# A change to a kernel

A Trainium2 kernel in raw Bass. Each change is traced through the code before it is run; then its result is given, and at the end why.

## The inputs

From the reference program:

~~~python
D_MODEL = 1024
BATCH = 1
SEQ = 256
DEPTH = 2
PLE_DIM = 256
N_EVEN = (DEPTH + 1) // 2
N_ODD = DEPTH // 2
D_FF = 2816
NORM_EPS = 1e-6
LN_EPS = 1e-5
GM_CHUNK = 128
GM_HEADS = 8
GM_HEAD_DIM = 128
GM_WIDTH = GM_HEADS * GM_HEAD_DIM
SSD_HEAD_DIM = 64
SSD_HEADS = 16
SSD_INNER = SSD_HEADS * SSD_HEAD_DIM
SSD_GROUPS = 2
SSD_STATE = 128
SSD_CONV = 4
SSD_CHUNK = 128
SSD_CONV_CH = SSD_INNER + 2 * SSD_GROUPS * SSD_STATE
HYB_IN = 2 * GM_WIDTH + SSD_INNER + SSD_CONV_CH + SSD_HEADS
HYB_OUT = GM_WIDTH + SSD_INNER
MLA_HEADS = 16
MLA_NOPE = 128
MLA_ROPE = 64
MLA_V = 128
MLA_Q_LORA = 256
MLA_KV_LORA = 128
MLA_QK = MLA_NOPE + MLA_ROPE
MLA_IN = MLA_Q_LORA + MLA_KV_LORA + MLA_ROPE
ROPE_BASE = 10000.0
ATTN_BLOCK = 128
kernel_name = "hybrid_gmlp_ssd_mla_macaron"
~~~

The reference program's inputs, by name, type and shape:

~~~text
x: float32 [1, 256, 1024]
p: float32 [2, 1, 256, 256]
positions: int32 [1, 256]
ffn1_pre_g: float32 [2, 1024]
ffn1_w_in: float32 [2, 1024, 5632]
ffn1_w_down: float32 [2, 2816, 1024]
ffn1_post_g: float32 [2, 1024]
mix_pre_g: float32 [2, 1024]
mix_post_g: float32 [2, 1024]
ffn2_pre_g: float32 [2, 1024]
ffn2_w_in: float32 [2, 1024, 5632]
ffn2_w_down: float32 [2, 2816, 1024]
ffn2_post_g: float32 [2, 1024]
ple_pre_g: float32 [2, 1024]
ple_w_gate: float32 [2, 1024, 1024]
ple_w_proj: float32 [2, 256, 1024]
ple_post_g: float32 [2, 1024]
hyb_w_in: float32 [1, 1024, 4624]
gm_ln_g: float32 [1, 1024]
gm_ln_b: float32 [1, 1024]
gm_w_s: float32 [1, 8, 128, 128]
gm_b_s: float32 [1, 8, 128]
ssd_conv_w: float32 [1, 4, 1536]
ssd_conv_b: float32 [1, 1536]
ssd_dt_bias: float32 [1, 16]
ssd_a_log: float32 [1, 16]
ssd_d: float32 [1, 16]
ssd_norm_g: float32 [1, 1024]
hyb_w_out: float32 [1, 2048, 1024]
mla_w_in: float32 [1, 1024, 448]
mla_q_norm_g: float32 [1, 256]
mla_kv_norm_g: float32 [1, 128]
mla_w_uq: float32 [1, 256, 3072]
mla_w_ukv: float32 [1, 128, 4096]
mla_w_out: float32 [1, 2048, 1024]
~~~

## The kernel

This version passes the check below. Parts that the changes do not touch are left out, as marked.

~~~python
from contextlib import ExitStack
import numpy as np
import concourse.bass as bass
from concourse import mybir
D = 1024
SEQ = 256
P = 128
D_FF = 2816
PLE = 256
BANK = 512
UNIT = 2048
RING = 3
KT = D // P
# ... lines 14 to 27 left out
STAGES = [("ffn", 0), ("hyb", 0), ("ffn", 1), ("ple", 0), ("ffn", 2), ("mla", 0), ("ffn", 3), ("ple", 1)]
N_UNITS = {"ffn": FFN_UNITS, "hyb": 26, "ple": 5, "mla": 15}
def hybrid_trunk(nc, stages, a, out):
# ... lines 31 to 35 left out
    for s, (kind, _) in enumerate(stages):
        first[s] = n_units
        n_units += N_UNITS[kind]
    NS = len(stages)
    ctx = ExitStack()
    with ctx:
        base = 16512
        at = [base]
        def place(name, shape, dt=f32, offset=None):
            size = int(np.prod(shape[1:])) * (2 if dt == bf16 else 4)
            if offset is None:
                offset = at[0]
                at[0] += (size + 31) // 32 * 32
            return nc.alloc_sbuf_tensor_at(name, shape, dt, offset=offset)
        raw = place("raw", [P, RING, UNIT])
        WH = place("WH", [P, RING, UNIT], f32r)
        WL = place("WL", [P, RING, UNIT], f32r)
        x_at = at[0]
        XH = place("XH", [P, KT, SEQ], f32r)
        XL = place("XL", [P, KT, SEQ], f32r)
        c_at = at[0]
        CH = place("CH", [P, 16, SEQ], f32r)
# ... lines 58 to 64 stand in the diff
        ident = place("ident", [P, P])
        zeros = place("zeros", [P, BANK], bf16)
        stat = place("stat", [P, 128])
        nhalf = place("nhalf", [P, 8])
        tri = place("tri", [P, P])
        cmask = place("cmask", [P, 2 * P])
        cosT = place("cosT", [P, 2, ROPE // 2])
        sinT = place("sinT", [P, 2, ROPE // 2])
        mark = place("mark", [P, 8])
# ... lines 74 to 81 left out
        gsb = place("gsb", [P, 2, D], offset=s_at + 8192)
        p_raw = place("p_raw", [P, 2, SEQ], offset=c_at + 8192)
        p_hi = place("p_hi", [P, 2, SEQ], f32r, offset=c_at + 8192 + 2048)
        p_lo = place("p_lo", [P, 2, SEQ], f32r, offset=c_at + 8192 + 4096)
        PS = ctx.enter_context(nc.psum_tensor("PS", [P, 8, BANK], f32))
        A, B, C, T = 0, 1, 2, 3
        def acc(t):
            return PS[:, 4 + 2 * t:6 + 2 * t, :]
        sems = {}
        def sem(name):
# ... lines 92 to 100 stand in the diff
        def link(eng, name, ins):
            chains[name] += 1
            ins.then_inc(sem(name), 1)
            eng.wait_ge(sem(name), chains[name])
        def unit_at(n, k, step):
            return n if k is None else k * step + n
        def load_unit(sp, n, k=None, step=0):
            if n >= RING:
                sp.wait_ge(sem("w_hi"), unit_at(n - RING + 1, k, step))
                sp.wait_ge(sem("w_lo"), unit_at(n - RING + 1, k, step))
            if k is None:
                src = a["stream"][n, :, :]
            else:
                src = a["stream"][bass.ds(k * step + n, 1), :, :].rearrange("a p n -> (a p) n")
            sp.dma_start(raw[:, n % RING, :], src).then_inc(sem(f"raw{n % RING}"), 16)
        def split_hi(act, n, k=None, step=0):
# ... lines 117 to 120 left out
            if n >= RING:
                act.wait_ge(sem("w_used"), unit_at(n - RING + 1, k, step))
            act.activation(WH[:, n % RING, :], raw[:, n % RING, :], ACT.Copy).then_inc(sem("w_hi"), 1)
        def split_lo(dve, n, k=None, step=0):
            if n >= n_units:
                return
            dve.wait_ge(sem("w_hi"), unit_at(n + 1, k, step))
            dve.tensor_tensor(WL[:, n % RING, :], raw[:, n % RING, :], WH[:, n % RING, :],
                              ALU.subtract).then_inc(sem("w_lo"), 1)
        def split_lo_half(eng, n, part):
            eng.wait_ge(sem("w_hi"), n + 1)
            cols = slice(part * UNIT // 2, (part + 1) * UNIT // 2)
            return eng.tensor_tensor(WL[:, n % RING, cols], raw[:, n % RING, cols], WH[:, n % RING, cols], ALU.subtract)
# ... lines 134 to 146 left out
        def tok(t):
            return slice(t * P, (t + 1) * P)
        by_pool = {first[s] + 1: s for s in range(1, NS)}
        def split_done(pe, n, k=None, step=0):
            if k is None and n in by_pool:
                pe.wait_ge(sem("w_lo_pool"), 2 * by_pool[n])
                pe.wait_ge(sem("w_lo_half"), by_pool[n])
            else:
                pe.wait_ge(sem("w_lo"), unit_at(n + 1, k, step))
# ... lines 156 to 161 left out
        def wide(pe, n, t, bank, xh, xl, kt, start, stop, done=None, k=None, step=0, middle=None):
            split_done(pe, n, k, step)
            wh = whole(WH, n).rearrange("p (k n) -> p k n", k=2)
            wl = whole(WL, n).rearrange("p (k n) -> p k n", k=2)
            for c in range(2):
                if c and middle is not None:
                    middle()
                for q in range(2):
                    ins = product(pe, PS[:, bank + c, :], xh[:, kt + q, tok(t)], xl[:, kt + q, tok(t)],
                                  wh[:, q, c * BANK:(c + 1) * BANK], wl[:, q, c * BANK:(c + 1) * BANK],
                                  start and q == 0, stop and q == 1)
                if (t, c) == (1, 1):
                    ins.then_inc(sem("w_used"), 1)
                elif done:
                    ins.then_inc(sem(done), 1)
        def col(s, t, what):
            c = (2 * s + t) * 8 + what
            return stat[:, c:c + 1]
        SQ, RS = 0, 1
        POST_RS, POST_SQ = 2, 3
        def post_factor(s):
            return 0.5 if stages[s][0] == "ffn" else 1.0
        def half(a_):
            return slice(a_ * BANK, (a_ + 1) * BANK)
# ... lines 186 to 192 stand in the diff
        def post_square(act, s, t):
            for b in range(2):
                if stages[s][0] == "ple":
                    ple_sigmoid(act, s, t, b)
            for b in range(2):
                src, ready, value = source(s, t, b)
                act.wait_ge(ready, value)
                act.activation(junk[:, t, half(b)], src, ACT.Square, scale=1.0 / 32 / post_factor(s),
                               accum_out=col(s, t, POST_SQ + b)).then_inc(sem("post_sq"), 1)
        def h_ready(eng, s, t, b=1):
            if s:
                eng.wait_ge(sem("h_new"), 4 * (s - 1) + 2 * t + b + 1)
            else:
                eng.wait_ge(sem(f"x_loaded{t}"), 16)
        def pre_square(act, s, t):
            h_ready(act, s, t)
            act.activation(junk[:, t, :], h[:, t, :], ACT.Square, scale=1.0 / 32, accum_out=col(s, t, SQ))\
               .then_inc(sem("pre_sq"), 1)
        def inverse_rms(pool, s, t):
            pool.wait_ge(sem("pre_sq"), 2 * s + t + 1)
            link(pool, "pool_chain", pool.tensor_scalar(col(s, t, RS), col(s, t, SQ), 1.0, EPS, ALU.mult, ALU.add))
            pool.tensor_tensor(col(s, t, RS), col(s, t, RS), nhalf[:, 0:1], ALU.pow).then_inc(sem("pre_rs"), 1)
        def gained(dve, s, t, b):
            src, ready, value = source(s, t, b)
            dve.wait_ge(ready, value)
# ... lines 218 to 224 stand in the diff
                                                        EPS / post_factor(s) ** 2, ALU.add, ALU.add))
            pool.tensor_tensor(col(s, t, POST_RS), col(s, t, POST_RS), nhalf[:, 0:1], ALU.pow)\
# ... lines 227 to 264 stand in the diff
            if s + 1 < NS:
                return lambda: transpose_x(pe, s + 1, 0)
        def x_there(pe, s, t, a_):
            pe.wait_ge(sem("x_lo"), 4 * s + 2 * t + a_ + 1)
        def x_half(tile, t, a_):
# ... lines 270 to 280 stand in the diff
                   .then_inc(sem("x_lo"), 1)
        def load_table(act, func):
            act.activation(mark[:, 4:5], nhalf[:, 0:1], func)
        def boundary_act(act, s, split_to):
            m = first[s] if s < NS else n_units
            if s:
                post_square(act, s - 1, 0)
            if s == NS:
                post_square(act, s - 1, 1)
                return
            if s:
                split_to(m + 1)
            x_high(act, s, 0)
            split_to(m + 1)
            if s:
                post_square(act, s - 1, 1)
            pre_square(act, s, 0)
            split_to(m + 3 if stages[s][0] == "ple" else m + 2)
            if stages[s][0] == "mla":
                return
            x_high(act, s, 1)
            pre_square(act, s, 1)
            if stages[s][0] == "ffn":
                if s == 0:
                    act.wait_ge(sem("consts"), 1)
# ... lines 306 to 327 stand in the diff
        def boundary_pool(pool, s):
            if s:
                post_inverse_rms(pool, s - 1, 0)
                if s < NS:
                    for n in (first[s], first[s] + 1):
                        split_lo_half(pool, n, 0).then_inc(sem("w_lo_pool"), 1)
                post_inverse_rms(pool, s - 1, 1)
            if s == NS:
                return
            for t in range(1 if stages[s][0] == "mla" else 2):
                inverse_rms(pool, s, t)
        def load_gains(pool, s):
# ... lines 340 to 348 stand in the diff
                return v if k is None else k * 2 + v
            def n1(d=0):
                v = 6 * f + c + 1 - d
                return v if k is None else k + v
            start = c == 0 and k is None
            width = CHUNK // 2 if half else CHUNK
            units = 1 if half else 2
            per = KT // units
            pairs = [(j, t) for j in range(2 * units) for t in range(2)]
            for j, t in lagged(range(4)) if start else pairs:
                up, part = j // units, j % units
# ... lines 360 to 365 left out
                if start and not up:
                    x_there(pe, s, t, part)
                if up and part == 0 and t == 0 and not start:
                    pe.wait_ge(sem("h_lo"), n1(1))
                if up and part == 0 and t == 1:
                    pe.wait_ge(sem("silu"), n2(0))
                bank = (C, A)[t] if up else (A, B)[t]
                for q in range(per):
                    if start and (j, t, q) == (1, 0, per - 1):
                        transpose_x(pe, s, 1, (0,))
                    kt = part * per + q
                    ins = product(pe, PS[:, bank, 0:width], XH[:, kt, tok(t)], XL[:, kt, tok(t)],
                                  wh[:, q, :], wl[:, q, :], kt == 0, kt == KT - 1)
                if t == 1:
                    ins.then_inc(sem("w_used"), 1)
                elif part == units - 1:
                    ins.then_inc(sem("up" if up else "gate"), 1)
            return n2, n1
        def ffn_down_pe(pe, g, j, t, k=None):
            wide(pe, g + j, t, 4 + 2 * t, HH, HL, 2 * j, False, False, None, k, 6)
        def ffn_transpose_pe(pe, n2, kts=4):
            for t in range(2):
                pe.wait_ge(sem("acted"), n2(t))
# ... lines 389 to 392 left out
            ins.then_inc(sem("h_tr"), 1)
        def ffn_pe(pe, s):
            f, u = stages[s][1], first[s]
# ... lines 396 to 406 left out
            n2, n1 = ffn_chunk_pe(pe, f, s, g, FULL, half=True)
# ... lines 408 to 411 left out
            pe.wait_ge(sem("h_lo"), n1())
            wide(pe, g + 4, 0, 4, TH, TL, 0, False, True, "out_done")
            ffn_down_pe(pe, g + 2, 1, 1)
            wide(pe, g + 4, 1, 6, TH, TL, 0, False, True, "out_done", middle=next_x(pe, s))
        def ffn_product_done(eng, name, f, c, t, n, k):
            if t == 0:
                eng.wait_ge(sem(name), unit_at(6 * f + c + 1, k, 1))
            else:
                eng.wait_ge(sem("w_used"), unit_at(n + 1, k, 6))
        def ffn_silu(act, s, f, c, n, k=None, width=CHUNK):
            for t in range(2):
                v = 12 * f + 2 * c + t + 1
                ffn_product_done(act, "gate", f, c, t, n, k)
                if c == 0:
                    act.wait_ge(sem("pre_rs"), 2 * s + t + 1)
                if v > 2:
                    act.wait_ge(sem("acted"), v - 2 if k is None else k * 2 + (v - 2))
                act.activation(sg[:, t, 0:width], PS[:, (A, B)[t], 0:width], ACT.Silu, scale=col(s, t, RS))\
                   .then_inc(sem("silu"), 1)
# ... lines 431 to 434 left out
        def ffn_high(act, f, c, k=None, kts=4, high=HH):
            v = 6 * f + c + 1
            act.wait_ge(sem("h_tr"), v if k is None else k + v)
            act.activation(h_tile(high, kts), h_bank(kts), ACT.Copy).then_inc(sem("h_hi"), 1)
        def ffn_low(dve, f, c, k=None, kts=4, high=HH, low=HL):
            v = 6 * f + c + 1
            dve.wait_ge(sem("h_hi"), v if k is None else k + v)
            dve.tensor_tensor(h_tile(low, kts), h_bank(kts), h_tile(high, kts), ALU.subtract)\
               .then_inc(sem("h_lo"), 1)
        def ffn_mult(dve, s, f, c, n, k=None, width=CHUNK):
            for t in range(2):
                ffn_product_done(dve, "up", f, c, t, n, k)
                if c == 0:
                    dve.wait_ge(sem("silu"), 12 * f + t + 1)
                if t == 0 and 6 * f + c > 0:
                    w = 6 * f + c
                    dve.wait_ge(sem("h_tr"), w if k is None else k + w)
                dve.scalar_tensor_tensor(act_h[:, t, 0:width], PS[:, (C, A)[t], 0:width], col(s, t, RS),
                                         sg[:, t, 0:width], ALU.mult, ALU.mult).then_inc(sem("acted"), 1)
        def ffn_act(act, s, done, split_to):
            f, u = stages[s][1], first[s]
# ... lines 456 to 474 left out
            if s + 1 < NS and stages[s + 1][0] == "ple":
                act.wait_ge(sem("p_loaded"), 16 * (stages[s + 1][1] + 1))
                act.activation(p_hi[:, :, :], p_raw[:, :, :], ACT.Copy).then_inc(sem("p_hi"), 1)
            ffn_high(act, f, FULL, kts=2, high=TH)
            split_to(g + 5)
        def ffn_dve(dve, s, done, split_to):
            f, u = stages[s][1], first[s]
# ... lines 482 to 500 left out
            if s + 1 < NS and stages[s + 1][0] == "ple":
                dve.wait_ge(sem("p_hi"), stages[s + 1][1] + 1)
                dve.tensor_tensor(p_lo[:, :, :], p_raw[:, :, :], p_hi[:, :, :], ALU.subtract)\
                   .then_inc(sem("p_lo"), 1)
            ffn_low(dve, f, FULL, kts=2, high=TH, low=TL)
        def ffn_pool(pool, s):
            if s + 1 < NS and stages[s + 1][0] == "hyb":
                hyb_early(pool)
            if s + 1 < NS and stages[s + 1][0] == "mla":
                h_ready(pool, s, 1)
                mla_early(pool)
            if s + 1 < NS and stages[s + 1][0] == "ple":
                h_ready(pool, s, 1)
                pool.dma_start(p_raw[:, :, :], a["p_t"][stages[s + 1][1]].rearrange("(k p) n -> p k n", p=P))\
                    .then_inc(sem("p_loaded"), 16)
# ... lines 516 to 526 stand in the diff
                     middle=(lambda: transpose_x(pe, s, 1)) if (j, t) == (0, 0) else None)
        def ple_sigmoid(act, s, t, b):
            i, n = stages[s][1], 2 * t + b
            if n < 3:
                act.wait_ge(sem("ple_gate"), 3 * i + n + 1)
            else:
                act.wait_ge(sem("w_used"), first[s] + 5)
            act.wait_ge(sem("pre_rs"), 2 * s + t + 1)
            act.activation(gsb[:, t, half(b)], PS[:, n, :], ACT.Sigmoid, scale=col(s, t, RS)).then_inc(sem("ple_sig"), 1)
# ... lines 536 to 542 stand in the diff
            load_table(act, ACT.Sigmoid)
        def ple_dve(dve, s, done, split_to):
            split_to(first[s] + 4)
        for name in ("p_loaded", "p_hi", "p_lo", "ple_gate", "ple_sig"):
            sem(name)
        XBC, Z, V, UU = (0, 1, 2), (3, 4), (5, 6), (7, 8)
# ... lines 549 to 568 left out
        vt = hn
        gm_g = place("gm_g", [P, GM_W], offset=c_at)
        gm_b = place("gm_b", [P, GM_W], offset=c_at + 4096)
        dt_w = place("dt_w", [P, KT, HEADS], offset=c_at + 16384)
        dt_hi = place("dt_hi", [P, KT, HEADS], f32r, offset=c_at + 16384 + 512)
        dt_lo = place("dt_lo", [P, KT, HEADS], f32r, offset=c_at + 16384 + 1024)
# ... lines 575 to 585 left out
        CW, CB, BS = smc(0, 48), smc(48, 12), smc(60, 8)
# ... lines 587 to 604 left out
        def per_head(ap, n, width):
            return ap.unsqueeze(2).broadcast_to([P, n, width])
# ... lines 607 to 612 left out
        def hyb_pe(pe, s):
            u = first[s]
            def gemm(idx, parts=(0, 1)):
# ... lines 616 to 618 left out
                for j, t in order:
# ... lines 620 to 627 left out
                    for q in range(4):
                        if (idx, j, t, q) == (0, 1, 0, 3):
                            transpose_x(pe, s, 1, (0,))
                        kt = 4 * j + q
                        ins = product(pe, PS[:, PAIR[idx] + t, :], XH[:, kt, tok(t)], XL[:, kt, tok(t)],
                                      wh[:, q, :], wl[:, q, :], kt == 0, kt == KT - 1)
                    if t == 1:
                        ins.then_inc(sem("w_used"), 1)
# ... lines 636 to 654 left out
            def cumulated(t, g):
# ... lines 656 to 663 left out
                for r in range(GH):
                    c = t * HEADS + g * GH + r
                    ins = pe.matmul(PS[:, CT + r // 4, (r % 4) * P:(r % 4 + 1) * P],
                                    DA[:, c:c + 1].broadcast_to([P, P]), tri[:, :], start=True, stop=True)
# ... lines 668 to 692 left out
            def transpose_out(src, t, done):
                for q in range(8):
                    ins = pe.transpose(PS[:, CT + q // 4, (q % 4) * P:(q % 4 + 1) * P],
                                       src[:, t, q * P:(q + 1) * P], ident[:, :])
                ins.then_inc(sem(done), 1)
            def out_unit(j, t):
# ... lines 699 to 703 left out
                wide(pe, u + 18 + j, t, 4 + 2 * t, CH, CL, 2 * j, j == 0, j == 7, "out_done" if j == 7 else None,
# ... lines 705 to 714 left out
            for kt in range(KT):
                ins = product(pe, PS[0:HEADS, P1, 0:SEQ], dt_hi[:, kt, :], dt_lo[:, kt, :], XH[:, kt, :], XL[:, kt, :],
                              kt == 0, kt == KT - 1)
# ... lines 718 to 720 left out
            for t in range(2):
                ins = pe.transpose(PS[:, P1, t * HEADS:(t + 1) * HEADS], dtT[:, tok(t)], ident[0:HEADS, 0:HEADS])
# ... lines 723 to 728 left out
            pe.matmul(PS[:, C, 32:48], tri[:, P - 1:P].broadcast_to([P, P]), DA[:, 0:HEADS], start=True, stop=True)\
# ... lines 730 to 791 left out
        def hyb_act(act, s, done, split_to):
            u = first[s]
            def evacuate(idx):
                act.wait_ge(sem("w_used"), u + 2 * idx + 2)
                if idx in XBC:
                    if idx:
                        act.wait_ge(sem("hy_trx"), idx)
                    dst, f = xt[:, :, :], ACT.Copy
# ... lines 800 to 807 left out
                if idx == 0:
                    act.wait_ge(sem("pre_rs"), 2 * s + 2)
                for t in range(2):
                    ins = act.activation(dst[:, t, :], PS[:, PAIR[idx] + t, :], f, scale=col(s, t, RS))
                ins.then_inc(sem("hy_ev"), 1)
            def first_tap(j):
# ... lines 814 to 818 left out
                for q in range(4):
                    c = 4 * j + q
                    ins = act.activation(ca[:, q, :], cx[:, c, 0:SEQ], ACT.Identity, bias=CB[:, c:c + 1],
                                         scale=CW[:, 4 * c:4 * c + 1])
# ... lines 823 to 829 left out
            def copy_xs(t):
                act.wait_ge(sem("hy_back"), t + 1)
                act.activation(xs[:, t, :], flat_pair(CT), ACT.Copy).then_inc(sem("hy_xs"), 1)
            def out_high(t, base, tr, hi):
                act.wait_ge(sem(tr), t + 1)
                act.activation(CH[:, base:base + 8, tok(t)],
                               pair(CT).rearrange("p a (k n) -> p (a k) n", n=P), ACT.Copy).then_inc(sem(hi), 1)
            split_to(u + 2)
            act.wait_ge(sem("hy_dtw"), 16)
            act.activation(dt_hi[:, :, :], dt_w[:, :, :], ACT.Copy).then_inc(sem("hy_dth"), 1)
# ... lines 840 to 877 left out
            act.activation(Btok[:, :], PS[:, C, 0:2 * P], ACT.Copy).then_inc(sem("hy_bt"), 1)
# ... lines 879 to 896 left out
            act.activation(stT[:, :, :], pair(CT), ACT.Copy).then_inc(sem("hy_stv"), 1)
# ... lines 898 to 902 left out
        def hyb_dve(dve, s, done, split_to):
# ... lines 904 to 924 left out
            def segment(t, g):
# ... lines 926 to 932 left out
                chain(dve.tensor_tensor(Eg[:, g, :, :], flat_pair(CT).rearrange("p (h l) -> p h l", h=GH),
                                        per_head(ACS[:, c:c + GH], GH, P), ALU.subtract))
                dve.tensor_scalar(Eg[:, g, :, :], Eg[:, g, :, :], 0.0, None, ALU.min).then_inc(sem("hy_seg"), 1)
            def weigh(t, g):
                n = 2 * t + g
                dve.wait_ge(sem("hy_exp"), n + 1)
                dve.tensor_tensor(Eg[:, g, :, :], Eg[:, g, :, :],
                                  cbm[:, n, :].unsqueeze(1).broadcast_to([P, GH, P]), ALU.mult)\
# ... lines 941 to 953 left out
            def normalise(c):
                dve.wait_ge(sem("hy_mv"), c + 1)
                dve.wait_ge(sem("hy_rv"), c + 1)
                for r in range(8):
                    v = vt[:, c, r * P:(r + 1) * P]
                    ins = dve.tensor_scalar(v, v, MV[:, 2 * r:2 * r + 1], RV[:, r:r + 1], ALU.subtract, ALU.mult)
# ... lines 960 to 970 left out
            def out_low(t, base, hi, lo):
                dve.wait_ge(sem(hi), t + 1)
                dve.tensor_tensor(CL[:, base:base + 8, tok(t)], pair(CT).rearrange("p a (k n) -> p (a k) n", n=P),
                                  CH[:, base:base + 8, tok(t)], ALU.subtract).then_inc(sem(lo), 1)
# ... lines 975 to 986 left out
            dve.tensor_tensor(dt_lo[:, :, :], dt_w[:, :, :], dt_hi[:, :, :], ALU.subtract).then_inc(sem("hy_dtl"), 1)
# ... lines 988 to 1003 left out
            dve.wait_ge(sem("pre_rs"), 2 * s + 2)
# ... lines 1005 to 1031 left out
            dve.tensor_tensor(DTE, ACS[:, 32:48], ACS[:, 0:HEADS], ALU.subtract).then_inc(sem("hy_dea"), 1)
# ... lines 1033 to 1045 left out
            dve.tensor_tensor(cbm[:, :, :], PS[:, T, :].rearrange("p (n l) -> p n l", l=P),
                              tri[:, :].unsqueeze(1).broadcast_to([P, 4, P]), ALU.mult).then_inc(sem("hy_cbm"), 1)
# ... lines 1048 to 1089 left out
        def hyb_early(pool):
            pool.dma_start(dt_w[:, :, :], a["dt_w"]).then_inc(sem("hy_dtw"), 16)
            pool.dma_start(sm[:, 0:68], a["hy_cols"]).then_inc(sem("hy_small"), 16)
            pool.dma_start(sm[:, 68:116], a["hy_rows"].partition_broadcast(P)).then_inc(sem("hy_small"), 16)
# ... lines 1094 to 1097 left out
        def hyb_pool(pool, s):
# ... lines 1099 to 1101 left out
            pool.dma_start(gm_g[:, :], a["gm_g"].partition_broadcast(P)).then_inc(sem("hy_gm"), 16)
            pool.dma_start(gm_b[:, :], a["gm_b"].partition_broadcast(P)).then_inc(sem("hy_gm"), 16)
# ... lines 1104 to 1119 left out
            pool.wait_ge(sem("w_used"), first[s] + 18)
            pool.dma_start(ng[:, :], a["ssd_g"].partition_broadcast(P)).then_inc(sem("hy_ng"), 16)
# ... lines 1122 to 1146 left out
        LSQ, LRS = msm[:, 0:4], msm[:, 4:8]
# ... lines 1148 to 1163 left out
        def piece_emptied(pe, n):
            for m in range(n - 1, -1, -1):
                if PIECES[m][0] == PIECES[n][0]:
                    who = PIECES[m][1]
                    pe.wait_ge(sem(DONE[who]), sum(PIECES[i][1] == who for i in range(m + 1)))
                    return
        def piece_ready(eng, s, n):
            if PIECES[n][2] is None:
                eng.wait_ge(sem("ml_X"), sum(PIECES[i][2] is None for i in range(n + 1)))
            else:
                eng.wait_ge(sem("w_used"), first[s] + PIECES[n][2] + 1)
        def piece_filled(ins, n):
            ins.then_inc(sem("ml_X" if PIECES[n][2] is None else "w_used"), 1)
        def mla_pe(pe, s):
# ... lines 1178 to 1183 left out
            for j, t in lagged(range(2)):
# ... lines 1185 to 1190 left out
                for q in range(4):
# ... lines 1192 to 1195 left out
                    kt = 4 * j + q
                    ins = product(pe, PS[:, 2 * t, 0:448], XH[:, kt, tok(t)], XL[:, kt, tok(t)],
                                  wh[:, q, 0:448], wl[:, q, 0:448], kt == 0, kt == KT - 1)
                if t == 1:
                    ins.then_inc(sem("w_used"), 1)
                elif j == 1:
                    ins.then_inc(sem("ml_in"), 1)
            def rope_queries(t):
# ... lines 1204 to 1208 left out
                for c in range(2):
                    for q in range(2):
                        ins = product(pe, PS[:, PIECES[n][0][c], :], cTH[:, q, tok(t)], cTL[:, q, tok(t)],
# ... lines 1212 to 1214 left out
            def values(t, part):
# ... lines 1216 to 1218 left out
                for c in range(2):
                    cols = slice((2 * part + c) * BANK, (2 * part + c + 1) * BANK)
                    ins = product(pe, PS[:, PIECES[n][0][c], :], cTH[:, 2, tok(t)], cTL[:, 2, tok(t)],
# ... lines 1222 to 1258 left out
            def scores(hd):
# ... lines 1260 to 1262 left out
                for t in range(2):
                    n = (t + 1) * P
                    dst = PS[:, hd % 2, t * P:t * P + n]
                    pe.matmul(dst, qT[:, hd, tok(t)], kT[:, hd, 0:n], start=True, stop=False)
                    ins = pe.matmul(dst, qrT[lo:lo + 64, hd // 2, tok(t)], krT[lo:lo + 64, 0:n], start=False, stop=True)
# ... lines 1268 to 1284 left out
            def out_unit(j, t):
                pe.wait_ge(sem("ml_Olo"), j + 1)
                wide(pe, u + 7 + j, t, 4 + 2 * t, CH, CL, 2 * j, j == 0, j == 7, "out_done" if j == 7 else None,
                     middle=next_x(pe, s) if (j, t) == (7, 1) else None)
            def wait_emptied(upto):
                pe.wait_ge(sem("ml_XA"), sum(who == "act" for _, who, _ in PIECES[:upto + 1]))
                pe.wait_ge(sem("ml_XD"), sum(who == "dve" for _, who, _ in PIECES[:upto + 1]))
# ... lines 1292 to 1330 left out
        def mla_act(act, s, done, split_to):
            u = first[s]
            split_to(u + 2)
            def latent_squares(t):
                if t == 0:
                    act.wait_ge(sem("ml_in"), 1)
                else:
                    act.wait_ge(sem("w_used"), u + 2)
                act.wait_ge(sem("pre_rs"), 2 * s + t + 1)
                act.activation(junk[:, t, 0:Q_LORA], PS[:, 2 * t, 0:Q_LORA], ACT.Square, scale=col(s, t, RS),
                               accum_out=LSQ[:, t:t + 1])
                act.activation(junk[:, t, Q_LORA:Q_LORA + KV_LORA], PS[:, 2 * t, Q_LORA:Q_LORA + KV_LORA], ACT.Square,
                               scale=col(s, t, RS), accum_out=LSQ[:, 2 + t:3 + t]).then_inc(sem("ml_sq"), 1)
            def latents_high(t):
                act.wait_ge(sem("ml_tr"), t + 1)
                act.activation(cTH[:, :, tok(t)], PS[:, 2 * t + 1, 0:384].rearrange("p (k n) -> p k n", n=P), ACT.Copy)\
                   .then_inc(sem("ml_chi"), 1)
            def take(n):
                piece_ready(act, s, n)
                empty(n, lambda dst, src: act.activation(dst, src, ACT.Copy)).then_inc(sem("ml_XA"), 1)
# ... lines 1351 to 1373 left out
            def exponentials(hd):
                act.wait_ge(sem("ml_nm"), hd + 1)
                for t in range(2):
                    p = pr[:, hd % 2, t * P:t * P + (t + 1) * P]
                    c = 2 * hd + t
                    ins = act.activation(p, p, ACT.Exp, bias=NMX[:, c:c + 1], scale=SCALE, accum_out=SUM[:, c:c + 1])
                ins.then_inc(sem("ml_exp"), 1)
            def copy_pT(hd):
# ... lines 1382 to 1384 left out
                act.activation(pT[:, hd % 2, :], PS[:, C, 0:3 * P], ACT.Copy).then_inc(sem("ml_PTe"), 1)
            exponentials(0)
            exponentials(1)
            for j in range(8):
# ... lines 1389 to 1396 left out
                act.activation(CH[:, 2 * j:2 * j + 2, :], PS[:, T, :].rearrange("p (k n) -> p k n", n=SEQ), ACT.Copy)\
                   .then_inc(sem("ml_Ohi"), 1)
            split_to(u + 15)
        def mla_dve(dve, s, done, split_to):
            u = first[s]
            def rotate(x, y, t, n, tmp):
                c = cosT[:, t, :].unsqueeze(1).broadcast_to([P, n, HALF])
                sn = sinT[:, t, :].unsqueeze(1).broadcast_to([P, n, HALF])
# ... lines 1405 to 1416 left out
                dve.tensor_tensor(y0, w, x_, ALU.subtract)
                return dve.tensor_tensor(y1, y_, z_, ALU.add)
            tmp = (ra, rb, rc, rd)
            def latents(t):
# ... lines 1421 to 1425 left out
                link(dve, "dve_chain", rotate(PS[:, 2 * t, 384:448].rearrange("p (n a h) -> p n a h", n=1, a=2),
                                              kr.unsqueeze(1), t, 1, tmp))
                for twice in range(2):
                    lo = 384 + 64 * twice
                    ins = dve.tensor_scalar(cn[:, t, lo:lo + 64], kr.rearrange("p a h -> p (a h)"), col(s, t, RS), None,
                                            ALU.mult)
                ins.then_inc(sem("ml_cn"), 1)
            def latents_low(t):
                dve.wait_ge(sem("ml_chi"), t + 1)
                dve.tensor_tensor(cTL[:, :, tok(t)], PS[:, 2 * t + 1, 0:384].rearrange("p (k n) -> p k n", n=P),
                                  cTH[:, :, tok(t)], ALU.subtract)
                dve.tensor_copy(krT[:, tok(t)], PS[:, 2 * t + 1, 384:512]).then_inc(sem("ml_krT"), 1)
# ... lines 1438 to 1447 left out
            def maxima(hd):
# ... lines 1449 to 1451 left out
                for t in range(2):
                    c = 2 * hd + t
                    n = (t + 1) * P
                    ins = dve.tensor_tensor_reduce(out=pr[:, hd % 2, t * P:t * P + n], in0=PS[:, hd % 2, t * P:t * P + n],
                                                   in1=cmask[:, 2 * P - n:2 * P], scale=1.0, scalar=-3.0e38, op0=ALU.add,
# ... lines 1457 to 1473 left out
            split_lo_half(dve, u + 2, 1).then_inc(sem("w_lo"), 1)
# ... lines 1475 to 1494 left out
            for j in range(8):
# ... lines 1496 to 1503 left out
                dve.tensor_tensor(CL[:, 2 * j:2 * j + 2, :], PS[:, T, :].rearrange("p (k n) -> p k n", n=SEQ),
                                  CH[:, 2 * j:2 * j + 2, :], ALU.subtract).then_inc(sem("ml_Olo"), 1)
            split_to(u + 14)
        def mla_early(pool):
            pool.dma_start(cg[:, 0:Q_LORA], a["q_g"].partition_broadcast(P)).then_inc(sem("ml_cg"), 16)
            pool.dma_start(cg[:, Q_LORA:Q_LORA + KV_LORA], a["kv_g"].partition_broadcast(P)).then_inc(sem("ml_cg"), 16)
        def mla_pool(pool, s):
            for t in range(2):
# ... lines 1512 to 1517 left out
                pool.tensor_scalar(both, both, col(s, t, RS), None, ALU.mult).then_inc(sem("ml_rs"), 1)
                if t == 0:
                    split_lo_half(pool, first[s] + 2, 0).then_inc(sem("ml_half"), 1)
# ... lines 1521 to 1536 left out
        def prelude_pool(pool):
# ... lines 1538 to 1540 left out
            pool.dma_start(inv[:, :], a["inv"].partition_broadcast(P)).then_inc(sem("rope_pos"), 16)
        def prelude_act(act):
# ... lines 1543 to 1546 left out
            act.activation(sh[:, :, :], ang[:, :, :], ACT.Sin, scale=0.5).then_inc(sem("rope_sin"), 1)
        def prelude_dve(dve):
# ... lines 1549 to 1558 left out
            chain(dve.tensor_scalar(turns[:, :, :], turns[:, :, :], MAGIC, None, ALU.subtract))
# ... lines 1560 to 1568 left out
        has_mla = any(kind == "mla" for kind, _ in stages)
        PES = {"ffn": ffn_pe, "ple": ple_pe, "hyb": hyb_pe, "mla": mla_pe}
        ACTS = {"ffn": ffn_act, "ple": ple_act, "hyb": hyb_act, "mla": mla_act}
        DVES = {"ffn": ffn_dve, "ple": ple_dve, "hyb": hyb_dve, "mla": mla_dve}
        POOL = {"ffn": ffn_pool, "ple": lambda pool, s: None, "hyb": hyb_pool, "mla": mla_pool}
        block = ctx.enter_context(nc.Block())
# ... lines 1575 to 1580 stand in the diff
            for n in range(2, 2 * RING):
                load_unit(sp, n)
            rounds = (n_units - 2 * RING) // RING
            with sp.Fori(0, rounds) as k:
                for j in range(RING):
                    load_unit(sp, 2 * RING + j, k, RING)
            for n in range((2 + rounds) * RING, n_units):
                load_unit(sp, n)
            for t in range(2):
                for b in range(2):
                    h_ready(sp, NS, t, b)
                    sp.dma_start(out[tok(t), half(b)], h[:, t, half(b)]).then_inc(sem("stored"), 16)
# ... lines 1593 to 1599 stand in the diff
            pool.memset(zeros[:, :], 0.0)
            link(pool, "pool_chain", pool.memset(nhalf[:, :], -0.5))
            pool.affine_select(out=ident[:, :], in_=ident[:, :], compare_op=ALU.not_equal, fill=1.0, base=0,
                               pattern=[[-1, P]], channel_multiplier=1)
            pool.affine_select(out=tri[:, :], in_=tri[:, :], compare_op=ALU.is_ge, fill=0.0, base=0,
                               pattern=[[1, P]], channel_multiplier=-1)
            pool.affine_select(out=cmask[:, P:2 * P], in_=cmask[:, P:2 * P], compare_op=ALU.is_ge, fill=NEG,
                               base=0, pattern=[[-1, P]], channel_multiplier=1).then_inc(sem("consts"), 1)
            prelude_pool(pool)
            for s, (kind, _) in enumerate(stages):
# ... lines 1610 to 1615 left out
            boundary_pool(pool, NS)
        @block.scalar
        def _(act):
            done, split_to = splitter(act, split_hi)
            split_to(0)
            for s, (kind, _) in enumerate(stages):
                boundary_act(act, s, split_to)
                ACTS[kind](act, s, done, split_to)
            boundary_act(act, NS, split_to)
        @block.vector
        def _(dve):
            done, split_to = splitter(dve, split_lo)
            for s, (kind, _) in enumerate(stages):
                boundary_dve(dve, s, done, split_to)
                DVES[kind](dve, s, done, split_to)
            boundary_dve(dve, NS, done, split_to)
        def idle_products(pe, n):
            for _ in range(n):
                pe.matmul(PS[:, 7, :], zeros[:, 0:P], zeros[:, :], start=True, stop=True)
        @block.tensor
        def _(pe):
            pe.wait_ge(sem("consts"), 1)
            idle_products(pe, 16)
            for s, (kind, _) in enumerate(stages):
                if s == 0 or stages[s - 1][0] == "ple":
# ... lines 1641 to 1644 left out
def units_of(w, kts, cols):
    K, N = w.shape
    v = w.reshape(K // (kts * P), kts, P, N // cols, cols)
    return v.transpose(3, 0, 2, 1, 4).reshape(-1, P, kts * cols)
def ffn_units(w_in, w_down):
    gate, up = w_in[:, :D_FF], w_in[:, D_FF:]
    whole = FULL * CHUNK
    out, down = [], units_of(w_down, 2, D)
    for c in range(FULL):
        for w in (gate, up):
# ... lines 1655 to 1657 left out
    for w in (gate, up):
# ... lines 1659 to 1661 left out
def hybrid_units(w_in, w_out):
# ... lines 1663 to 1665 left out
    return [units_of(c, 4, CHUNK) for c in (xbc, z, v, u)] + [units_of(w_out, 2, D)]
def mla_units(w_in, w_uq, w_ukv, w_out):
    pad = np.zeros((D, BANK - w_in.shape[1]), w_in.dtype)
    q = w_uq.reshape(Q_LORA, HEADS, NOPE + ROPE)
    kv = w_ukv.reshape(KV_LORA, HEADS, NOPE + VD)
    return [units_of(np.concatenate([w_in, pad], axis=1), 4, BANK),
            units_of(q[:, :, NOPE:].reshape(Q_LORA, HEADS * ROPE), 2, D),
            units_of(kv[:, :, NOPE:].reshape(KV_LORA, HEADS * VD), 1, UNIT),
            units_of(kv[:, :, :NOPE].reshape(KV_LORA, HEADS * NOPE), 1, UNIT),
            units_of(q[:, :, :NOPE].reshape(Q_LORA, HEADS * NOPE), 2, D),
            units_of(w_out, 2, D)]
def mixer_arrays(w):
    dt_w = w["hyb_w_in"][0][:, 2 * GM_W + SSD_IN + CONV_CH:]
    conv_w = w["ssd_conv_w"][0].T.reshape(CONV_CH // P, P, 4).transpose(1, 0, 2).reshape(P, -1)
    conv_b = w["ssd_conv_b"][0].reshape(CONV_CH // P, P).T
    inv = np.float32(1.0) / np.float32(ROPE_BASE) ** (np.arange(0, ROPE, 2, dtype=np.float32) / np.float32(ROPE))
    return {
        "dt_w": dt_w.reshape(KT, P, HEADS).transpose(1, 0, 2),
# ... lines 1684 to 1691 left out
        "positions": w["positions"][0].reshape(2, P).T,
        "inv": inv,
    }
def stream_of(stages, w):
    out = []
    for kind, i in stages:
# ... lines 1698 to 1700 left out
        elif kind == "ple":
            out.append(units_of(w["ple_w_proj"][i], 2, D))
            out.append(units_of(w["ple_w_gate"][i], 2, D))
# ... lines 1704 to 1708 left out
def gains_of(stages, w, side):
    out = []
    for n, (kind, i) in enumerate(stages):
        name = {"ffn": "ffn1" if i % 2 == 0 else "ffn2", "ple": "ple", "hyb": "mix", "mla": "mix"}[kind]
        layer = i // 2 if kind == "ffn" else 1 if kind == "mla" else i
        out.append(w[f"{name}_{side}_g"][layer])
    return np.stack(out)
def kernel(**inputs):
    import concourse.bacc as _bacc
    from concourse.bass_utils import run_bass_kernel_spmd as _run
    w = {n: np.asarray(v) for n, v in inputs.items()}
# ... lines 1720 to 1726 stand in the diff
    arrays.update(mixer_arrays(w))
    arrays = {n: np.ascontiguousarray(v) for n, v in arrays.items()}
    nc = _bacc.Bacc("TRN2", target_bir_lowering=False, num_devices=1)
    aps = {n: nc.dram_tensor(n, v.shape, mybir.dt.from_np(v.dtype), kind="ExternalInput").ap()
           for n, v in arrays.items()}
    out = nc.dram_tensor("out", (SEQ, D), mybir.dt.float32, kind="ExternalOutput").ap()
    hybrid_trunk(nc, STAGES, aps, out)
    r = _run(nc, [arrays], core_ids=[0])
    return r.results[0]["out"].reshape(1, SEQ, D)
~~~

## The check

Each version is built for the chip and then run in the instruction-level simulator with its race detector on. The run must end, and the outputs must be finite and agree with the reference within bounds. A version can fail by a data race, a semaphore race, a deadlock, NaN or inf, wrong values, a read of memory that it has not written, or a refusal by the build. The simulator fills memory that was never written with NaN and refuses most reads of bytes that still belong to an earlier tile. The race detector takes semaphore waits and drains, with what follows from them, as order. Queue order serves between TensorE's matmuls and transposes, except in the row-tile case below; on another engine it does not order a compute instruction's write after an earlier compute instruction's read, whatever the distance. It also counts as data races, when nothing orders them, two engines on one PSUM bank and 32-partition quadrant, reads included; two matmuls from different row tiles of one tiling mode into one bank and quadrant; and two Pool instructions in which different Q7 cores both read or both write the same 16 partitions, the cores being counted from each operand's start partition. A wait on an engine's compute instruction covers its earlier compute instructions. Most reads of SBUF or PSUM bytes last written under another tensor's name are refused, padding included.

## Change 1, to the kernel above

~~~diff
--- before.py
+++ after.py
@@ -58,7 +58,7 @@
         CL = place("CL", [P, 16, SEQ], f32r)
         h = place("h", [P, 2, D])
         PG = place("PG", [P, D])
-        QG = place("QG", [P, D])
+        gT = place("gT", [P, NS, KT])
         hn_at = at[0]
         hn = place("hn", [P, 2, D])
         junk = place("junk", [P, 2, D])
@@ -92,9 +92,9 @@
             if name not in sems:
                 sems[name] = ctx.enter_context(nc.semaphore(name))
             return sems[name]
-        for name in ("raw0", "raw1", "raw2", "w_hi", "w_lo", "w_used", "x_loaded0", "x_loaded1", "consts", "pg", "qg",
-                     "out_done", "ple_done", "post_sq", "post_y", "post_rs", "w_lo_pool", "w_lo_half", "h_new", "pre_sq", "pre_rs", "hn_done",
-                     "x_tr", "x_hi", "x_lo", "gate", "silu", "up", "acted", "h_tr", "h_hi", "h_lo",
+        for name in ("raw0", "raw1", "raw2", "w_hi", "w_lo", "w_used", "x_loaded0", "x_loaded1", "consts", "pg", "gt",
+                     "out_done", "ple_done", "post_sq", "post_y", "post_rs", "w_lo_pool", "w_lo_half", "h_new", "pre_sq", "pre_rs",
+                     "x_tr", "x_gain", "x_hi", "x_lo", "gate", "silu", "up", "acted", "h_tr", "h_hi", "h_lo",
                      "act_chain", "dve_chain", "pool_chain", "stored"):
             sem(name)
         chains = {"dve_chain": 0, "pool_chain": 0}
@@ -186,7 +186,7 @@
         def source(s, t, b):
             n = 2 * t + b
             if stages[s][0] == "ple":
-                return gsb[:, t, half(b)], sem("ple_done"), 4 * sum(k == "ple" for k, _ in stages[:s]) + n + 1
+                return PS[:, 4 + n, :], sem("ple_done"), 4 * sum(k == "ple" for k, _ in stages[:s]) + n + 1
             if n == 3:
                 return PS[:, 7, :], sem("w_used"), first[s] + N_UNITS[stages[s][0]]
             return PS[:, 4 + n, :], sem("out_done"), 3 * sum(k != "ple" for k, _ in stages[:s]) + n + 1
@@ -218,7 +218,7 @@
             dve.wait_ge(sem("post_sq"), 4 * s + 2 * t + b + 1)
             if (t, b) == (0, 0):
                 dve.wait_ge(sem("pg"), 16 * (s + 1))
-            dve.tensor_tensor(hn[:, t, half(b)], src, PG[:, half(b)], ALU.mult).then_inc(sem("post_y"), 1)
+            dve.tensor_tensor(src, src, PG[:, half(b)], ALU.mult).then_inc(sem("post_y"), 1)
         def post_inverse_rms(pool, s, t):
             pool.wait_ge(sem("post_sq"), 4 * s + 2 * t + 2)
             link(pool, "pool_chain", pool.tensor_scalar(col(s, t, POST_RS), col(s, t, POST_SQ), col(s, t, POST_SQ + 1),
@@ -227,38 +227,25 @@
                 .then_inc(sem("post_rs"), 1)
         def update_h(dve, s, t, b):
             dve.wait_ge(sem("post_y"), 4 * s + 2 * t + b + 1)
-            dve.scalar_tensor_tensor(h[:, t, half(b)], hn[:, t, half(b)], col(s, t, POST_RS), h[:, t, half(b)],
+            dve.scalar_tensor_tensor(h[:, t, half(b)], PS[:, 4 + 2 * t + b, :], col(s, t, POST_RS), h[:, t, half(b)],
                                      ALU.mult, ALU.add).then_inc(sem("h_new"), 1)
         def behind(dve, s, t):
-            if s >= 0:
-                if stages[s][0] == "ple":
-                    ple_product(dve, s, t, 0)
-                    ple_product(dve, s, t, 1)
-                for b in range(2):
-                    gained(dve, s, t, b)
-                dve.wait_ge(sem("post_rs"), 2 * s + t + 1)
-                if t == 1 and s + 1 < NS:
-                    dve.wait_ge(sem("w_lo_pool"), 2 * (s + 1))
-                    dve.memset(mark[:, :], 0.0).then_inc(sem("w_lo"), 1)
+            if stages[s][0] == "ple":
+                ple_product(dve, s, t, 0)
+                ple_product(dve, s, t, 1)
             for b in range(2):
-                if s >= 0:
-                    update_h(dve, s, t, b)
-                if s + 1 < NS:
-                    normed(dve, s + 1, t, b)
-        def normed(dve, s, t, b):
-            h_ready(dve, s, t, b)
-            if (t, b) == (0, 0):
-                dve.wait_ge(sem("qg"), 16 * (s + 1))
-            dve.tensor_tensor(hn[:, t, half(b)], h[:, t, half(b)], QG[:, half(b)], ALU.mult)\
-               .then_inc(sem("hn_done"), 1)
+                gained(dve, s, t, b)
+            dve.wait_ge(sem("post_rs"), 2 * s + t + 1)
+            for b in range(2):
+                update_h(dve, s, t, b)
         def x_bank(s, t, a_):
             return (2 * t if t == 0 or stages[s][0] != "ffn" else 4) + a_
         def transpose_x(pe, s, t, halves=(0, 1)):
             for a_ in halves:
-                pe.wait_ge(sem("hn_done"), 4 * s + 2 * t + a_ + 1)
+                h_ready(pe, s, t, a_)
                 for q in range(4):
                     kt = 4 * a_ + q
-                    ins = pe.transpose(PS[:, x_bank(s, t, a_), q * P:(q + 1) * P], hn[:, t, kt * P:(kt + 1) * P],
+                    ins = pe.transpose(PS[:, x_bank(s, t, a_), q * P:(q + 1) * P], h[:, t, kt * P:(kt + 1) * P],
                                        ident[:, :])
                 ins.then_inc(sem("x_tr"), 1)
         def next_x(pe, s):
@@ -270,11 +257,18 @@
             return tile[:, 4 * a_:4 * a_ + 4, tok(t)]
         def x_psum(s, t, a_):
             return PS[:, x_bank(s, t, a_), :].rearrange("p (k n) -> p k n", n=P)
+        def x_gained(dve, s, t):
+            for a_ in range(2):
+                dve.wait_ge(sem("x_tr"), 4 * s + 2 * t + a_ + 1)
+                dve.tensor_tensor(x_psum(s, t, a_), x_psum(s, t, a_),
+                                  gT[:, s, 4 * a_:4 * a_ + 4].unsqueeze(2).broadcast_to([P, 4, P]), ALU.mult)\
+                   .then_inc(sem("x_gain"), 1)
         def x_high(act, s, t, halves=(0, 1)):
             for a_ in halves:
-                act.wait_ge(sem("x_tr"), 4 * s + 2 * t + a_ + 1)
+                act.wait_ge(sem("x_gain"), 4 * s + 2 * t + a_ + 1)
                 act.activation(x_half(XH, t, a_), x_psum(s, t, a_), ACT.Copy).then_inc(sem("x_hi"), 1)
         def x_low(dve, s, t):
+            x_gained(dve, s, t)
             for a_ in range(2):
                 dve.wait_ge(sem("x_hi"), 4 * s + 2 * t + a_ + 1)
                 dve.tensor_tensor(x_half(XL, t, a_), x_psum(s, t, a_), x_half(XH, t, a_), ALU.subtract)\
@@ -306,22 +300,33 @@
                 load_table(act, ACT.Silu)
         def boundary_dve(dve, s, done, split_to):
             m = first[s] if s < NS else n_units
-            behind(dve, s - 1, 0)
+            early = s and s < NS and stages[s - 1][0] != "ple"
+            if early:
+                split_lo_half(dve, m, 1)
+            if s:
+                behind(dve, s - 1, 0)
             if s == NS:
                 behind(dve, s - 1, 1)
                 return
             if s:
                 dve.wait_ge(sem("w_lo_pool"), 2 * s - 1)
-                split_lo_half(dve, m, 1).then_inc(sem("w_lo"), 1)
+                if early:
+                    dve.memset(mark[:, :], 0.0).then_inc(sem("w_lo"), 1)
+                else:
+                    split_lo_half(dve, m, 1).then_inc(sem("w_lo"), 1)
                 done[0] = m + 1
+            else:
+                dve.wait_ge(sem("gt"), 16)
             split_to(m)
             x_low(dve, s, 0)
             if s:
                 split_lo_half(dve, m + 1, 1).then_inc(sem("w_lo_half"), 1)
                 done[0] = m + 2
+                behind(dve, s - 1, 1)
+                dve.wait_ge(sem("w_lo_pool"), 2 * s)
+                dve.memset(mark[:, :], 0.0).then_inc(sem("w_lo"), 1)
             else:
                 split_to(m + 1)
-            behind(dve, s - 1, 1)
             x_low(dve, s, 1)
             if stages[s][0] != "mla":
                 split_to(m + 2)
@@ -340,9 +345,6 @@
             if s:
                 pool.wait_ge(sem("post_y"), 4 * s)
             pool.dma_start(PG[:, :], a["post_g"][s, :].partition_broadcast(P)).then_inc(sem("pg"), 16)
-            if s + 1 < NS:
-                pool.wait_ge(sem("hn_done"), 4 * s + 4)
-                pool.dma_start(QG[:, :], a["pre_g"][s + 1, :].partition_broadcast(P)).then_inc(sem("qg"), 16)
         def ffn_chunk_pe(pe, f, s, g, c, k=None, half=False):
             def n2(t):
                 v = 12 * f + 2 * c + t + 1
@@ -516,11 +518,11 @@
         def ple_pe(pe, s):
             i, u = stages[s][1], first[s]
             pe.wait_ge(sem("p_lo"), i + 1)
-            for t in range(2):
-                pe.wait_ge(sem("post_sq"), 4 * (s - 1) + 2 * t + 2)
-                pe.wait_ge(sem("post_y"), 4 * (s - 1) + 2 * t + 2)
-                wide(pe, u, t, 4 + 2 * t, p_hi, p_lo, 0, True, True)
-            for j, t in [(0, 0), (0, 1), (1, 0), (2, 0), (3, 0), (1, 1), (2, 1), (3, 1)]:
+            for j, t in [(-1, 0), (0, 0), (-1, 1), (0, 1), (1, 0), (2, 0), (3, 0), (1, 1), (2, 1), (3, 1)]:
+                if j < 0:
+                    h_ready(pe, s, t)
+                    wide(pe, u, t, 4 + 2 * t, p_hi, p_lo, 0, True, True)
+                    continue
                 if j == 0:
                     x_there(pe, s, t, 1)
                 wide(pe, u + 1 + j, t, 2 * t, XH, XL, 2 * j, j == 0, j == 3, "ple_gate" if j == 3 else None,
@@ -536,7 +538,7 @@
         def ple_product(dve, s, t, b):
             n = 2 * t + b
             dve.wait_ge(sem("ple_sig"), 4 * stages[s][1] + n + 1)
-            dve.tensor_tensor(gsb[:, t, half(b)], PS[:, 4 + n, :], gsb[:, t, half(b)], ALU.mult)\
+            dve.tensor_tensor(PS[:, 4 + n, :], PS[:, 4 + n, :], gsb[:, t, half(b)], ALU.mult)\
                .then_inc(sem("ple_done"), 1)
         def ple_act(act, s, done, split_to):
             split_to(first[s] + 4)
@@ -1575,6 +1577,7 @@
         @block.sync
         def _(sp):
             sp.dma_start(h[:, 0, :], a["x"][tok(0), :]).then_inc(sem("x_loaded0"), 16)
+            sp.dma_start(gT[:, :, :], a["pre_gt"]).then_inc(sem("gt"), 16)
             load_unit(sp, 0)
             load_unit(sp, 1)
             sp.dma_start(h[:, 1, :], a["x"][tok(1), :]).then_inc(sem("x_loaded1"), 16)
@@ -1593,7 +1596,6 @@
             sp.wait_ge(sem("stored"), 64)
         @block.gpsimd
         def _(pool):
-            pool.dma_start(QG[:, :], a["pre_g"][0, :].partition_broadcast(P)).then_inc(sem("qg"), 16)
             pool.memset(ident[:, :], 0.0)
             pool.memset(tri[:, :], 1.0)
             pool.memset(cmask[:, :], 0.0)
@@ -1720,7 +1722,7 @@
     arrays = {
         "x": w["x"][0],
         "stream": stream_of(STAGES, w),
-        "pre_g": gains_of(STAGES, w, "pre"),
+        "pre_gt": gains_of(STAGES, w, "pre").reshape(len(STAGES), KT, P).transpose(2, 0, 1),
         "post_g": gains_of(STAGES, w, "post"),
         "p_t": w["p"][:, 0].transpose(0, 2, 1),
     }
~~~

### Trace

1. The diff, hunk by hunk.
 - `QG` [P, D] becomes `gT` [P, NS, KT]; later SBUF addresses move down.
 - Semaphores `qg` and `hn_done` go; `gt` and `x_gain` come.
 - `source` for ple: PSUM bank 4+n instead of `gsb`.
 - `gained`: writes `src` (PSUM) in place, not `hn`.
 - `update_h`: reads bank 4+2t+b.
 - `behind`: loses the w_lo memset and `normed`; `transpose_x` waits `h_ready` and reads `h`.
 - `x_gained` added on DVE; `x_high` waits `x_gain`; `x_low` starts with `x_gained`.
 - `boundary_dve`: early half split, memsets of `mark` moved, `gt` wait.
 - `load_gains`: loses the QG load and the hn_done wait.
 - `ple_pe`: reordered, waits `h_ready`.
 - `ple_product`: in place in PSUM.
 - SP loads `gT`; Pool's first QG load goes; host passes `pre_gt`.

2. Is `gT` right and written before use? It has 8*8*4 = 256 bytes per partition against 4096, so space shrinks. Host: (8, 8, 128) transposed by (2, 0, 1) gives [128, 8, 8] with gT[p, s, kt] = g[s, kt*128+p]. A transposed x block puts column kt*128+p of `h` on partition p, so the factor matches. SP adds 16 to `gt`; DVE executes `dve.wait_ge(sem("gt"), 16)` at s = 0 before its first `x_low`. One load, one wait, later reads follow it.

3. Operand rules. `x_gained` takes one PSUM input and the SBUF `gT` broadcast with step 0, and writes fp32 PSUM. `gained` takes PSUM and PG; `ple_product` PSUM and gsb; `update_h` one PSUM tensor, a pointer scalar and `h`. The Trainium skill's PSUM page lets VectorE write 4-byte dtypes there and take at most one PSUM tensor input; all four comply.

4. Same-engine order on DVE. `gained` increments post_y; `update_h` waits `4 * s + 2 * t + b + 1`, its own producer. `ple_product` increments ple_done and `gained` waits it through `source`. The subtraction in `x_low` waits x_hi, which ACT raises after waiting x_gain of the same half, so it follows the in-place multiply.

5. Bank conflicts around x, t = 0: banks 0 and 1. DVE multiplies bank 0 after x_tr 4s+1, then bank 1 after 4s+2. ACT reads bank 0 after x_gain 4s+1, beside DVE on bank 1: different banks. DVE returns to bank 0 only after x_hi 4s+1. PE may fill bank 1 while DVE holds bank 0. For t = 1 the banks are 2, 3, or 4, 5 for ffn, with the same pattern.

6. Could the ffn's t = 1 transposes into banks 4, 5 overwrite the output that `update_h(s-1, 0, b)` still reads? The transpose waits h_new >= 4(s-1)+3 for half 0. That is raised by `update_h(s-1, 1, 0)`, which follows both t = 0 updates on DVE; the wait covers them. ACT's squares of banks 4, 5 precede `gained` by post_sq. Ordered.

7. Could stage s write banks 6, 7 too soon now that they live until `update_h`? In ple, `h_ready(pe, s, t)` with b = 1 waits h_new 4(s-1)+2t+2 before filling banks 4+2t and 5+2t: exactly both halves. For the others PE has executed the t = 1 transpose, waiting h_new 4s, before later work. Banks used earlier in hyb (`PAIR`), and the four lines after the ple test in the PE program, are left out; no printed line writes 6 or 7 early.

8. `h` gained a reader, PE. Its next writer is `update_h` at the end of that stage. DVE waited x_tr for all four halves in `x_gained`, so the write follows the reads.

9. Early split. With prev not ple, `split_lo_half(dve, m, 1)` waits w_hi m+1. After ffn, ACT ends with `split_to(g+5)`; the final wide uses g+4, so g+5 = m and unit m is split. After mla `split_to(u + 15)` is again m. If hyb's hidden end stopped short, `boundary_act` would still reach `split_to(m + 1)` after `post_square(act, s - 1, 0)`, which needs only out_done and no DVE update. Slot m % 3 of WL: ACT waited w_used m-2, so PE has left it. No cycle.

10. The early split has no increment. The memset after `behind` raises w_lo to m+1, following `w_lo_pool` 2s-1 (Pool's half). A wait on the memset covers the earlier DVE split. The second memset raises w_lo to m+2 after w_lo_pool 2s and after DVE's half of m+1. One increment per unit; `done[0]` goes m+1, m+2 to match.

11. Do two memsets race on `mark`, or with ACT's `load_table` on mark[:, 4:5]? Between the two, DVE waits x_hi, whose ACT producer waited an x_gain issued after the first memset. The Silu load follows `x_high(act, s, 1)`, hence an x_gain after the second memset. Earlier loads precede ACT's post_sq, which DVE waits in `gained` before the first memset. Closed, as far as loads are printed.

12. Deadlock at a normal boundary, s = 1. PE stops in the last t = 1 wide for h_new 2. DVE needs post_sq for t = 0 and post_rs from Pool; ACT and Pool can supply both. PE transposes, DVE gains, ACT copies, DVE subtracts, splits m+1 (w_hi m+2 came before ACT's `x_high`), then runs `behind(0, 1)`. ACT has post_square(0, 1) after x_high, so it arrives. h_new 4 then frees t = 1.

13. Ple, s = 3: (-1, 0) needs w_lo m+1, given by the early memset. (0, 0) needs unit m+1's halves and x_lo for t = 0; its middle needs h_new 12, which `behind(2, 1)` gives. ACT's split of m+3 needs w_used m+1, from (-1, 1), which needs the same h_new. w_used still rises in unit order, u before u+1. DVE's x_low(3, 1) then gets x_hi. No circle. At s = 4, transposes into the gate banks 0, 1 wait h_new 14, past the sigmoids.

14. Removed waits. Pool lost hn_done 4s+4. PG's reload keeps `post_y` 4s, after all four `gained`, the only PG readers. Pool's `inverse_rms` for t = 1 waits pre_sq and so h_new 4s; for mla only t = 0 is there, but post_y 4s already implies the previous stage's last product. p_raw and mla_early keep their own `h_ready`. No generic code writes or reads `hn` now, and no printed line still waits hn_done.

15. s = 0 and s = NS: `early` is falsy; `behind` is skipped at 0, and both halves run at NS. ple 1's final output takes bank 4+n and h_new 32 to the store.

16. Weighing. No fault follows from the printed lines. The riskiest new access is `update_h` reading banks 4 to 7 later than before, against PE's next writes; `h_ready` in `transpose_x` and `ple_pe` closes it. What remains is hidden bank use in hyb and just after ple. The forecast is a pass.

Verdict before the run: it passes the check (chance of passing: 80 in 100).

### Result

The version passed the check. It also gave the right result on a Trainium2 chip.

## Why change 1 passed

A near version failed with a data race:

~~~text
PsumBankConflict: PSUM bank conflict (core 0): DVE READ(PS) and the earlier Activation READ(PS) both use PSUM bank 0, partitions 0-31, and nothing orders them: the earlier instruction is Activation instruction #5 and engine DVE is only synchronized with Activation instructions through #2.
Prior Instruction I-452 : ACT Activation out=[dt.float32r@XH_52_set+768:[[2048, 128], [1, 128]]] in=[dt.float32@PS_set+384:[[4096, 128], [1, 128]], 0, dt.float32@gT_58_set+3:[[64, 128], [1, 1]], 0] func=ActivationFunctionType.Copy  update:S[x_hi]++1
[cut]
~~~

From that version to this one (the hunks that bear on the fault; 2 others are left out):

~~~diff
--- before.py
+++ after.py
@@ -254,21 +254,24 @@
         def x_there(pe, s, t, a_):
             pe.wait_ge(sem("x_lo"), 4 * s + 2 * t + a_ + 1)
-        def x_psum(s, t, kt):
-            return PS[:, x_bank(s, t, kt // 4), (kt % 4) * P:(kt % 4 + 1) * P]
-        def gain(s, kt):
-            return gT[:, s, kt:kt + 1]
+        def x_half(tile, t, a_):
+            return tile[:, 4 * a_:4 * a_ + 4, tok(t)]
+        def x_psum(s, t, a_):
+            return PS[:, x_bank(s, t, a_), :].rearrange("p (k n) -> p k n", n=P)
+        def x_gained(dve, s, t):
+            for a_ in range(2):
+                dve.wait_ge(sem("x_tr"), 4 * s + 2 * t + a_ + 1)
+                dve.tensor_tensor(x_psum(s, t, a_), x_psum(s, t, a_),
+                                  gT[:, s, 4 * a_:4 * a_ + 4].unsqueeze(2).broadcast_to([P, 4, P]), ALU.mult)\
+                   .then_inc(sem("x_gain"), 1)
         def x_high(act, s, t, halves=(0, 1)):
             for a_ in halves:
-                act.wait_ge(sem("x_tr"), 4 * s + 2 * t + a_ + 1)
-                for kt in range(4 * a_, 4 * a_ + 4):
-                    act.activation(XH[:, kt, tok(t)], x_psum(s, t, kt), ACT.Copy, scale=gain(s, kt))\
-                       .then_inc(sem("x_hi"), 1)
+                act.wait_ge(sem("x_gain"), 4 * s + 2 * t + a_ + 1)
+                act.activation(x_half(XH, t, a_), x_psum(s, t, a_), ACT.Copy).then_inc(sem("x_hi"), 1)
         def x_low(dve, s, t):
+            x_gained(dve, s, t)
             for a_ in range(2):
-                for kt in range(4 * a_, 4 * a_ + 4):
-                    dve.wait_ge(sem("x_hi"), 16 * s + 8 * t + kt + 1)
-                    ins = dve.scalar_tensor_tensor(XL[:, kt, tok(t)], x_psum(s, t, kt), gain(s, kt), XH[:, kt, tok(t)],
-                                                   ALU.mult, ALU.subtract)
-                ins.then_inc(sem("x_lo"), 1)
+                dve.wait_ge(sem("x_hi"), 4 * s + 2 * t + a_ + 1)
+                dve.tensor_tensor(x_half(XL, t, a_), x_psum(s, t, a_), x_half(XH, t, a_), ALU.subtract)\
+                   .then_inc(sem("x_lo"), 1)
         def load_table(act, func):
             act.activation(mark[:, 4:5], nhalf[:, 0:1], func)
~~~

The easiest place to break was the sharing of an x bank between ACT and DVE. One bank holds four transposed 128-column blocks. Both engines must read all four, and DVE now also writes them.

The rule comes from the check and the message: two engines on one PSUM bank and quadrant need an order, reads included. The PSUM skill page agrees.

The near version split the copy per block. Each of ACT's four `activation` calls on a bank raised `x_hi`, and DVE waited only `16 * s + 8 * t + kt + 1` before reading block kt. The message's ACT read is `PS_set+384` with `gT_58_set+3`, so kt 3 of stage 0. It is Activation #5, and DVE was synchronized only through #2. That makes #2 the kt 0 copy. The DVE read is likely `scalar_tensor_tensor` on kt 0, which nothing orders after ACT's reads of blocks 1 to 3 of bank 0.

The passing version hands over whole banks. DVE multiplies after `x_tr`. ACT then waits `x_gain` and copies the half in one instruction, and DVE's subtraction waits `sem("x_hi"), 4 * s + 2 * t + a_ + 1`, raised after that whole read. While ACT reads bank 0, `x_gained` may work on bank 1, a different bank.

The trace in hindsight. Step 5 decided it: "DVE returns to bank 0 only after x_hi 4s+1" is the order the near version lacked, and step 4 gives the matching waits.

Step 13 is false in "transposes into the gate banks 0, 1 wait h_new 14": `h_ready` asks 13 for bank 0 and 14 for bank 1. The conclusion stands, since `update_h` for t = 0 follows both products, which wait `ple_sig`.

Step 16 ranks `update_h` as the riskiest access, while the neighbouring failure was in the x banks that step 5 had closed.

Step 7 rested on left-out lines for hyb bank use, and steps 9 and 12 on the unprinted `splitter`. The pass settles those doubts for the simulator; the chip run gave the right result.

To carry over. When a PSUM bank passes between two engines in pieces, check that each wait covers the other engine's last access to the whole bank, reads included, and not just the piece about to be read.
